# A change to a kernel

A Trainium2 kernel in raw Bass. Each change is traced through the code before it is run; then its result is given, and at the end why.

## The inputs

From the reference program:

~~~python
D_MODEL = 1024
BATCH = 1
SEQ = 512
DEPTH = 1
HEAD_DIM = 64
N_ATTN_HEADS = 8
ATTN_WIDTH = N_ATTN_HEADS * HEAD_DIM
N_CONV_GROUPS = 8
CONV_WIDTH = D_MODEL - ATTN_WIDTH
CONV_K = 3
IN_WIDTH = 3 * ATTN_WIDTH + 3 * CONV_WIDTH
DILATED_BRANCHES = ((128, 1), (512, 4), (2048, 16))
MAX_HALF = max(w // 2 for w, _ in DILATED_BRANCHES)
Q_BLOCK = 128
N_EXPERTS = 32
TOP_K = 4
D_FF = D_MODEL
SWIGLU_ALPHA = 1.702
SWIGLU_LIMIT = 7.0
EXPERT_BLOCK = 256
RMS_EPS = 1e-5
NEG_INF = -1e30
kernel_name = "hybrid_dilated_attn_shortconv_moe_encoder"
_drawn_inputs = setup_inputs
def setup_inputs(seed: int = 0) -> dict:
    key = jax.random.key(seed)
    ks = jax.random.split(key, 16)
    f32 = jnp.float32
    def gain(k, n):
        return jnp.ones((DEPTH, n), f32) + 0.02 * jax.random.normal(k, (DEPTH, n), f32)
    return {
        "x": jax.random.normal(ks[0], (BATCH, SEQ, D_MODEL), f32),
        "mix_norm_g": gain(ks[1], D_MODEL),
        "w_in": jax.random.normal(ks[2], (DEPTH, D_MODEL, IN_WIDTH), f32) * D_MODEL ** -0.5,
        "conv_w": jax.random.normal(ks[3], (DEPTH, CONV_K, CONV_WIDTH), f32) * CONV_K ** -0.5,
        "attn_out_norm_g": gain(ks[4], ATTN_WIDTH),
        "conv_out_norm_g": gain(ks[5], CONV_WIDTH),
        "w_out": jax.random.normal(ks[6], (DEPTH, D_MODEL, D_MODEL), f32) * D_MODEL ** -0.5,
        "ffn_norm_g": gain(ks[7], D_MODEL),
        "w_router": jax.random.normal(ks[8], (DEPTH, D_MODEL, N_EXPERTS), f32) * D_MODEL ** -0.5,
        "b_router": 0.01 * jax.random.normal(ks[9], (DEPTH, N_EXPERTS), f32),
        "w_gate_up": jax.random.normal(ks[10], (DEPTH, N_EXPERTS, D_MODEL, 2 * D_FF), f32) * D_MODEL ** -0.5,
        "b_gate_up": 0.01 * jax.random.normal(ks[11], (DEPTH, N_EXPERTS, 2 * D_FF), f32),
        "w_down": jax.random.normal(ks[12], (DEPTH, N_EXPERTS, D_FF, D_MODEL), f32) * D_FF ** -0.5,
        "b_down": 0.01 * jax.random.normal(ks[13], (DEPTH, N_EXPERTS, D_MODEL), f32),
        "final_norm_g": jnp.ones((D_MODEL,), f32) + 0.02 * jax.random.normal(ks[14], (D_MODEL,), f32),
    }
def setup_inputs(seed=0):
    import zlib
    import numpy as np
    out = dict(_drawn_inputs(seed))
    spreads = {}
    factors = {'b_gate_up': 8.0, 'b_down': 8.0, 'final_norm_g': 2.873}
    for name, (base, spread) in spreads.items():
        noise = np.random.default_rng([zlib.crc32(name.encode()), seed]).standard_normal(out[name].shape)
        drawn = base * np.exp(spread * noise) if base else spread * noise
        out[name] = __import__('jax').numpy.asarray(drawn.astype(out[name].dtype))
    for name, factor in factors.items():
        out[name] = (out[name] * factor).astype(out[name].dtype)
    return out
~~~

## The kernel

This version passes the check below. Parts that the changes do not touch are left out, as marked.

~~~python
from contextlib import ExitStack
import math
import concourse.bass as bass
from concourse import mybir
P = 128
F32 = mybir.dt.float32
F32R = mybir.dt.float32r
I32 = mybir.dt.int32
U32 = mybir.dt.uint32
ALU = mybir.AluOpType
ACT = mybir.ActivationFunctionType
AX = mybir.AxisListType
SEQ, D_MODEL = 512, 1024
TT = SEQ // P
KD = D_MODEL // P
HEADS, HEAD_DIM = 8, 64
# ... lines 17 to 21 left out
D_FF = D_MODEL
EPS = 1e-5
LIMIT, ALPHA = 7.0, 1.702
CHUNK = 2048
RAW_FRONT, SPLIT_FRONT = 4, 2
RAW = 12
GU_CHUNKS = D_MODEL // P
DN_CHUNKS = D_FF // (2 * P)
JOB = GU_CHUNKS + DN_CHUNKS
IN_FLIGHT = 3
BODY = 1
TURNS = BODY * JOB // RAW
FIRST = 2
TILE = 96
# ... lines 36 to 41 stand in the diff
NONE = 65535
MASKED = -1e30
def front_chunks():
# ... lines 45 to 53 left out
def build(nc, x, mix_norm_g, w_in, conv_w, attn_out_norm_g, conv_out_norm_g, w_out, ffn_norm_g,
          w_router, b_router, w_gate_up, b_gate_up, w_down, b_down, final_norm_g, out):
    chunks = front_chunks()
    N_IN = len(chunks)
    N_FRONT = N_IN + D_MODEL // (2 * P)
    tiles_of = [TT if c[0] == "v" else 2 for c in chunks]
    first_tile = [sum(tiles_of[:i]) for i in range(N_IN + 1)]
# ... lines 61 to 63 left out
    ctx = ExitStack()
    def sb(name, shape, dt=F32):
        return ctx.enter_context(nc.sbuf_tensor(name, shape, dt))
    def sem(name):
        return ctx.enter_context(nc.semaphore(name))
    def overlay(offset, *tensors):
        with ExitStack() as c:
            if offset:
                c.enter_context(nc.sbuf_tensor(f"before_{tensors[0][0]}", [P, offset // 4], F32))
            got = [c.enter_context(nc.sbuf_tensor(n, s, d)) for n, s, d in tensors]
        return got if len(got) > 1 else got[0]
    with ctx:
        raw01 = sb("raw01", [P, RAW_FRONT, CHUNK])
        with ExitStack() as front_only:
            hi01 = front_only.enter_context(nc.sbuf_tensor("hi01", [P, SPLIT_FRONT, CHUNK], F32R))
            lo01 = front_only.enter_context(nc.sbuf_tensor("lo01", [P, SPLIT_FRONT, CHUNK], F32R))
# ... lines 80 to 100 left out
        w_r = sb("w_r", [P, KD, E])
        b_r = sb("b_r", [P, E])
        K, W = 1024, 896
        merged = overlay(0, ("merged", [P, KD, SEQ], F32))
        sq_x = overlay(0, ("sq_x", [P, D_MODEL], F32))
        xnT_hi, xnT_lo = overlay(16 * K, ("xnT_hi", [P, KD, SEQ], F32R), ("xnT_lo", [P, KD, SEQ], F32R))
        qk_hi, qk_lo = overlay(48 * K, ("qk_hi", [P, 2, 2, SEQ], F32R), ("qk_lo", [P, 2, 2, SEQ], F32R))
        v_sb = overlay(64 * K, ("v_sb", [P, TT, AW], F32))
        x_sb = overlay(64 * K, ("x_sb", [P, TT, D_MODEL], F32))
        probs, pT = overlay(80 * K, ("probs", [P, TT, SEQ], F32), ("pT", [P, 2, TT, SEQ], F32))
        diff, step4, step16, seen, seen_b, seen_c = overlay(
            80 * K, ("diff", [P, W], I32), ("step4", [P, W], I32), ("step16", [P, W], I32),
            ("seen", [P, W], F32), ("seen_b", [P, W], F32), ("seen_c", [P, W], F32))
        absd, log_m, bias_h, gb_sb, gc_sb, u_sb, z_sb, sq_sb, tap = overlay(
            104 * K, ("absd", [P, W], F32), ("log_m", [P, W], F32), ("bias_h", [P, 2, W], F32),
            ("gb_sb", [P, SEQ], F32), ("gc_sb", [P, SEQ], F32), ("u_sb", [P, 2, SEQ], F32),
            ("z_sb", [P, SEQ + 2], F32), ("sq_sb", [P, 2, SEQ], F32), ("tap", [P, SEQ], F32))
        mT_hi, mT_lo = overlay(16 * K, ("mT_hi", [P, KD, SEQ], F32R), ("mT_lo", [P, KD, SEQ], F32R))
        x1 = overlay(48 * K, ("x1", [P, TT, D_MODEL], F32))
        x1T = overlay(64 * K, ("x1T", [P, KD, SEQ], F32))
        xn = x1
        sq_x1 = overlay(126 * K, ("sq_x1", [P, D_MODEL], F32))
        pick_1, chosen_p = overlay(64 * K, ("pick_1", [P, TT, TILE], F32), ("chosen_p", [P, TT, TOPK, E], F32))
        pick, iota_n = overlay(28 * K, ("pick", [P, TT, TILE], F32), ("iota_n", [P, TILE], F32))
        empty = overlay(88 * K, ("empty", [P, ROWS // P * 4], U32))
        (logits, top_v, top_i, top_f, gexp, gsum, chosen, mask, rank, dest_f, dest, entry,
         iota_e, base_e, before, cnt_f, token, token_1) = overlay(
            92 * K, ("logits", [P, TT, E], F32), ("top_v", [P, TT, 8], F32), ("top_i", [P, TT, 8], U32),
# ... lines 129 to 133 left out
            ("token", [P, TT], F32), ("token_1", [P, TT], F32))
        raw_b = overlay(32 * K, ("raw_b", [P, 2, CHUNK], F32))
        raw_f = overlay(0, ("raw_f", [P, 2, CHUNK], F32))
# ... lines 137 to 148 stand in the diff
        params_loaded = sem("params_loaded")
        g_mix_loaded = sem("g_mix_loaded")
        front_loaded = [sem(f"front_loaded{i}") for i in range(RAW_FRONT)]
# ... lines 152 to 186 left out
        b_gu_loaded, b_dn_loaded = sem("b_gu_loaded"), sem("b_dn_loaded")
        b_gu_spread, b_dn_spread = sem("b_gu_spread"), sem("b_dn_spread")
        w_loaded = [sem(f"w_loaded{i}") for i in range(RAW)]
        w_used = sem("w_used")
        gather_list_loaded, x_gathered = sem("gather_list_loaded"), sem("x_gathered")
        x_got_cleared = sem("x_got_cleared")
# ... lines 193 to 199 stand in the diff
        sum_loaded = [sem(f"sum_loaded{t}") for t in range(TT)]
        ss_f_ready, var_f_ready, std_f_ready = sem("ss_f_ready"), sem("var_f_ready"), sem("std_f_ready")
        rstd_f_ready, out_ready, out_stored = sem("rstd_f_ready"), sem("out_ready"), sem("out_stored")
        def raw_slot(m):
            for ring in (raw01, raw_a, raw_d, raw_b, raw_e, raw_c):
                if m < ring.shape[1]:
                    return ring[:, m, :]
                m -= ring.shape[1]
        def gu_chunk(n, i):
            return i if n == 0 else n * JOB - DN_CHUNKS + i
        def dn_chunk(n, i):
            return n * JOB + 2 * GU_CHUNKS + i
        def last_dn_chunk(i):
            return FIRST * JOB - DN_CHUNKS + i
        def later(first, b, step):
            return first if isinstance(b, int) and b == 0 else b * step + first
        assert BODY * JOB == TURNS * RAW
        def expert(j):
            return j % E if isinstance(j, int) else j & (E - 1)
        def round_(j):
            return j // E if isinstance(j, int) else j >> (E.bit_length() - 1)
        def fixed(eng, value):
            return value if isinstance(value, int) else eng.snap(eng.to_reg(value))
        def job_no(eng, n, b):
            return fixed(eng, later(n, b, BODY))
        def turns_of(eng, b):
            return [fixed(eng, later(16 * (turn + 1), b, 16 * TURNS)) for turn in range(TURNS + 2)]
        def is_split(i):
            return next(c[0] for n, c in enumerate(chunks) if i < first_tile[n + 1]) == "qk"
        def conv_tile(c):
            return [t for i in range(N_IN) if chunks[i][0] == "conv" for t in range(first_tile[i], first_tile[i + 1])][c]
# ... lines 231 to 234 left out
        def first_half(ring, n):
            return ring[:, 0, :].rearrange("p (k two n) -> p k two n", k=KD, two=2)[:, :, n, :]
        def bodies(eng):
            eng.wait_ge(extra_ready, 1)
            extra = eng.value_load(extra_sb[0:1, 0:1], min_val=0, max_val=ROUNDS - 1)
            jobs = extra * E + (E - FIRST + BODY - 1)
            return eng.snap(jobs if BODY == 1 else (jobs * 171) >> 9)
        def wait_used(eng, s):
            if s < N_IN:
                eng.wait_ge(proj_ready, first_tile[s + 1])
            elif (s - N_IN) % 2 == 0:
                eng.wait_ge(mix_half_used, (s - N_IN) // 2 + 1)
            else:
                eng.wait_ge(mix_ready, 2 * TT * ((s - N_IN) // 2 + 1))
        block = ctx.enter_context(nc.Block())
        @block.sync
        def _(sp):
            for t in range(TT):
                sp.dma_start(x_sb[:, t, :], x[0, t * P:(t + 1) * P, :]).then_inc(x_loaded[t], 16)
            w_in_v = w_in[0].rearrange("(k p) n -> p k n", p=P)
            for s in range(N_FRONT):
                if s >= RAW_FRONT:
                    sp.wait_ge(front_hi, s - RAW_FRONT + 1)
                    sp.wait_ge(front_lo, s - RAW_FRONT + 1)
                slot = raw01[:, s % RAW_FRONT, :]
                for n in range(2):
                    if s < N_IN:
                        c = chunks[s][1 + n]
                        src = w_in_v[:, :, c * P:(c + 1) * P]
                        dst = slot.rearrange("p (k two n) -> p k two n", k=KD, two=2)[:, :, n, :]
                    else:
                        c = 2 * (s - N_IN) + n
                        src, dst = w_out[0, c * P:(c + 1) * P, :], slot[:, n * D_MODEL:(n + 1) * D_MODEL]
                    sp.dma_start(dst, src).then_inc(first_loaded[n] if s == 0 else front_loaded[s % RAW_FRONT], 16)
            def load_gu(e, i, m, b, turns):
                wait_slot(m, b, turns)
# ... lines 271 to 278 stand in the diff
                if m >= RAW:
                    sp.wait_ge(w_used, used)
                    return
                if m < RAW_FRONT:
                    s = N_IN + m
                    sp.wait_ge(front_hi, s + 1)
                    sp.wait_ge(front_lo, s + 1)
                elif m == RAW_FRONT:
                    sp.wait_ge(conv_ready, NC_)
                    sp.wait_ge(sq_attn_summed, NA)
                    sp.wait_ge(sq_conv_summed, NC_)
                    sp.wait_ge(scores_taken, HEADS * TT)
                elif m == RAW_FRONT + 2:
                    sp.wait_ge(lists_emptied, 16)
                elif m == RAW_FRONT + 3:
                    wait_used(sp, N_FRONT - 1)
                elif m == RAW_FRONT + 5:
                    sp.wait_ge(ss_1_ready, TT)
                elif m == RAW_FRONT + 6:
                    sp.wait_ge(router_ready, TT)
            def job(n, b=0):
                j, turns = job_no(sp, n, b), turns_of(sp, b)
                e, before_e = fixed(sp, expert(j)), fixed(sp, expert(j - 1))
                for i in range(GU_CHUNKS):
                    load_gu(e, i, gu_chunk(n, i), b, turns)
                for i in range(DN_CHUNKS):
                    load_dn(before_e, i, dn_chunk(n - 1, i), b, turns)
            for i in range(GU_CHUNKS):
                load_gu(0, i, i, 0, turns_of(sp, 0))
            job(1)
            count = bodies(sp)
            with sp.Fori(0, count) as b:
                for n in range(FIRST, FIRST + BODY):
                    job(n, b)
            turns = turns_of(sp, count)
            last_e = fixed(sp, expert(later(FIRST - 1, count, BODY)))
            for i in range(DN_CHUNKS):
                load_dn(last_e, i, last_dn_chunk(i), count, turns)
            sp.wait_ge(extra_ready, 1)
            sp.wait_ge(lists_ready, 16 * TT * TOPK)
            sp.dma_start(g_fin_row[:, :], final_norm_g.partition_broadcast(P)).then_inc(g_fin_loaded, 16)
            stored, used = (fixed(sp, later(FIRST * n, count, BODY * n)) for n in (16, JOB))
            sp.wait_ge(y_stored, stored)
            sp.wait_ge(w_used, used)
            for t in range(TT):
                sp.dma_start(raw01[:, t, 0:D_MODEL], sum_rows[t * P:(t + 1) * P, :]).then_inc(sum_loaded[t], 16)
            for t in range(TT):
                sp.wait_ge(out_ready, t + 1)
                sp.dma_start(out[0, t * P:(t + 1) * P, :], raw01[:, t, 0:D_MODEL]).then_inc(out_stored, 16)
            sp.wait_ge(out_stored, 16 * TT)
        @block.gpsimd
        def _(pool):
# ... lines 331 to 359 left out
            def bias(h):
# ... lines 361 to 363 left out
                made(pool.tensor_scalar(bias_h[:, h % 2, :], absd[:, :], -slope * HEAD_DIM ** 0.5, None, ALU.mult))
                pool.tensor_tensor(bias_h[:, h % 2, :], bias_h[:, h % 2, :], log_m[:, :], ALU.add)\
                    .then_inc(bias_ready, 1)
            bias(0)
            per_p = [(g_merge[:, 0:NA], attn_out_norm_g[0].rearrange("(k p) -> p k", p=P)),
                     (g_merge[:, NA:KD], conv_out_norm_g[0].rearrange("(k p) -> p k", p=P)),
# ... lines 370 to 373 left out
                     (g_ffn_row[:, :], ffn_norm_g[0].partition_broadcast(P)),
                     (b_r[:, :], b_router[0].partition_broadcast(P)),
# ... lines 376 to 378 left out
            def convolve(c):
                dst = merged[:, NA + c, :]
                pool.wait_ge(proj_taken, conv_tile(CONV_DONE[c]) + 1)
                made(pool.tensor_tensor(z_sb[:, 1:SEQ + 1], gc_sb[:, :], u_sb[:, c % 2, :], ALU.mult))
                made(pool.tensor_scalar(dst, z_sb[:, 0:SEQ], conv_c[:, 0, c:c + 1], None, ALU.mult))
                for i in (1, 2):
                    made(pool.tensor_scalar(tap[:, :], z_sb[:, i:SEQ + i], conv_c[:, i, c:c + 1], None, ALU.mult))
                    made(pool.tensor_tensor(dst, dst, tap[:, :], ALU.add))
                pool.tensor_tensor(dst, dst, gb_sb[:, :], ALU.mult).then_inc(conv_ready, 1)
# ... lines 388 to 393 left out
            for c in range(1, NC_):
                convolve(c)
            pool.wait_ge(scores_ready, HEADS * TT)
            for t in range(TT):
                pool.dma_start(x1[:, t, :], x[0, t * P:(t + 1) * P, :]).then_inc(x_again, 16)
            pool.wait_ge(pair_ready, NA)
            made(pool.memset(empty[:, :], NONE))
            pool.dma_start(lists.rearrange("(p r) c -> p (r c)", p=P), empty[:, :]).then_inc(lists_emptied, 16)
            pool.iota(iota_e[:, :], pattern=[[1, E]], base=0, channel_multiplier=0,
                      allow_small_or_imprecise_dtypes=True).then_inc(consts_made, 1)
            pool.iota(base_e[:, :], pattern=[[LIST, E]], base=0, channel_multiplier=0,
# ... lines 405 to 417 left out
            for t in range(2, TT):
                pool.wait_ge(xn_scaled, t + 1)
                pool.tensor_tensor(xn[:, t, :], xn[:, t, :], g_ffn_row[:, :], ALU.mult).then_inc(xn_pool_ready, 1)
            last_token = pool.to_reg(SEQ - 1)
            def list_row(j):
                return fixed(pool, expert(j) * LIST + round_(j) * TILE)
            def load_list(dst, row, done):
                pool.dma_start(dst[0:TILE, :], lists[bass.ds(row, TILE), :]).then_inc(done, 16)
            def gather(j):
                row, lists_, turned = list_row(j), fixed(pool, j * 16 - 16), fixed(pool, j * 2)
                pool.wait_ge(x_gathered, j * 16 - 16)
                load_list(gather_list, row, gather_list_loaded)
                pool.wait_ge(xn_stored, 16 * TT)
                pool.wait_ge(gather_list_loaded, lists_)
                pool.wait_ge(got_turned, turned)
                gather_rows()
            def gather_rows():
                pool.indirect_dma_start(out=x_got[0:TILE, :], out_offset=None, in_=xn_rows,
                                        in_offset=bass.IndirectOffsetOnAxis(ap=gather_list[0:TILE, 0:1], axis=0),
                                        bounds_check=last_token, oob_is_err=False).then_inc(x_gathered, 16)
            def scatter(j, after):
                pool.wait_ge(y_ready, fixed(pool, j + 1))
                then = after()
                pool.wait_ge(x1_stored, 16 * TT)
                pool.wait_ge(lists_ready, 16 * TT * TOPK)
                pool.indirect_dma_start(out=sum_rows, in_=y_out[0:TILE, :], in_offset=None,
                                        out_offset=bass.IndirectOffsetOnAxis(ap=scatter_list[0:TILE, 0:1], axis=0),
# ... lines 445 to 454 stand in the diff
                load_list(scatter_list, row, scatter_list_loaded)
            pool.wait_ge(x_got_cleared, 1)
            pool.wait_ge(xn_stored, 16 * TT)
# ... lines 458 to 461 left out
            pool.wait_ge(entry_made, 1)
            pool.wait_ge(entry_ready, 1)
            for n in range(TT * TOPK):
# ... lines 465 to 472 stand in the diff
                gather(j + 1)
                if n > 1:
# ... lines 475 to 486 stand in the diff
            with pool.Fori(0, count) as b:
                for n in range(FIRST, FIRST + BODY):
                    job(n, b)
            end = fixed(pool, later(FIRST, count, BODY))
            dn_loads = fixed(pool, later(FIRST * 16, count, BODY * 16))
            row = scatter(end - 2, lambda: list_row(end - 1))
            pool.wait_ge(b_dn_loaded, dn_loads)
            load_scatter_list(end - 1, row)
            spread_dn()
            stored = scatter(end - 1, lambda: fixed(pool, end * 16))
# ... lines 497 to 499 left out
        def _(act):
# ... lines 501 to 512 left out
            def split_front(s):
                act.wait_ge(front_loaded[s % RAW_FRONT], front_loads(s))
                if s >= SPLIT_FRONT:
                    wait_used(act, s - SPLIT_FRONT)
                act.activation(hi01[:, s % SPLIT_FRONT, :], raw01[:, s % RAW_FRONT, :], ACT.Copy)\
                   .then_inc(front_hi, 1)
# ... lines 519 to 536 left out
            for s in range(3):
                for n in range(tiles_of[s]):
                    take(s, n)
                if s < 2:
                    split_front(s + 2)
# ... lines 542 to 553 left out
            for h in range(HEADS):
# ... lines 555 to 557 left out
                split_front(s + 1)
                act.wait_ge(max_ready, h + 1)
                for t in range(TT):
                    act.activation(probs[:, t, :], probs[:, t, :], ACT.Exp, bias=neg_max[:, h * TT + t:h * TT + t + 1],
                                   scale=HEAD_DIM ** -0.5, accum_out=den[:, h * TT + t:h * TT + t + 1])\
# ... lines 563 to 570 left out
                    square_conv((h - 5) // 2)
            take(N_IN - 2, 1)
            take_pair(NA - 1)
            split_front(N_IN)
# ... lines 575 to 587 stand in the diff
            def split_merged(k):
                if k >= NA:
                    act.wait_ge(conv_ready, k - NA + 1)
                act.activation(mT_hi[:, k, :], merged[:, k, :], ACT.Copy, scale=g_merge[:, k:k + 1])\
# ... lines 592 to 595 left out
            split_front(N_IN + 1)
            square_conv(3)
            for k in range(NA, KD):
                split_merged(k)
            act.wait_ge(var_g_ready, 1)
            act.activation(std_g, std_g, ACT.Sqrt).then_inc(std_g_ready, 1)
            act.wait_ge(probs_turned, HEADS * TT)
            load_bias_gu(0)
            load_bias_dn(0)
            split_front(N_IN + 2)
            split_front(N_IN + 3)
            def square_x1(t):
                act.wait_ge(mix_taken, TT * 2 + 2 * t + 2)
                act.dma_start(sum_rows[t * P:(t + 1) * P, :], x1[:, t, :]).then_inc(x1_stored, 16)
                if t:
                    act.wait_ge(ss_1_ready, t)
                act.activation(sq_x1[:, :], x1[:, t, :], ACT.Square, accum_out=ss_1[:, t:t + 1])\
# ... lines 613 to 631 left out
            for t in range(TT):
                act.activation(xn[:, t, :], x1[:, t, :], ACT.Copy, scale=rstd_1[:, t:t + 1]).then_inc(xn_scaled, 1)
# ... lines 634 to 641 left out
            def turned(j, dst, bank_ready, ready):
                for g in range(2):
                    act.wait_ge(bank_ready, j * 2 + (g + 1))
                    act.activation(dst[:, g * TT:(g + 1) * TT, :].rearrange("p k n -> p (k n)"), bank[6 + g][:, 0:TT * TILE],
                                   ACT.Copy).then_inc(ready, 1)
            def sigmoid(j):
# ... lines 648 to 654 stand in the diff
                act.activation(y_out[0:TILE, :], y_out[0:TILE, :], ACT.Copy,
                               scale=scatter_list[0:TILE, 1:2].bitcast(F32)).then_inc(y_ready, 1)
            turned(0, xT, got_turned, xT_ready)
            sigmoid(0)
            def job(n, b=0):
                j = job_no(act, n, b)
                load_bias_gu(j)
# ... lines 662 to 668 stand in the diff
            job(1)
            count = bodies(act)
            with act.Fori(0, count) as b:
                for n in range(FIRST, FIRST + BODY):
                    job(n, b)
# ... lines 674 to 680 stand in the diff
                act.wait_ge(sum_loaded[t], 16)
                if t:
                    act.wait_ge(ss_f_ready, t)
                act.activation(y_out[:, :], raw01[:, t, 0:D_MODEL], ACT.Square, accum_out=ss_f[:, t:t + 1])\
# ... lines 685 to 688 left out
        def _(dve):
# ... lines 690 to 701 left out
            dve.scalar_tensor_tensor(absd[:, :], absd[:, :], -1.0, absd[:, :], ALU.mult, ALU.max)\
               .then_inc(bits_ready, 1)
            for t in range(TT):
                dve.wait_ge(ss_x_ready, t + 1)
                dve.tensor_scalar(std_x[:, t:t + 1], ss_x[:, t:t + 1], 1.0 / D_MODEL, EPS, ALU.mult, ALU.add)\
# ... lines 707 to 710 left out
                dve.tensor_scalar(x_sb[:, t, :], x_sb[:, t, :], rstd_x[:, t:t + 1], None, ALU.mult)\
                   .then_inc(x_scaled, 1)
            def split_front(s):
                dve.wait_ge(front_hi, s + 1)
                dve.wait_ge(front_loaded[s % RAW_FRONT], front_loads(s))
                if s >= SPLIT_FRONT:
                    wait_used(dve, s - SPLIT_FRONT)
                dve.tensor_tensor(lo01[:, s % SPLIT_FRONT, :], raw01[:, s % RAW_FRONT, :],
                                  hi01[:, s % SPLIT_FRONT, :], ALU.subtract).then_inc(front_lo, 1)
# ... lines 720 to 726 left out
            for k in range(KD):
                dve.wait_ge(xnT_hi_ready, k + 1)
                dve.scalar_tensor_tensor(xnT_lo[:, k, :], bank[k][:, :], g_mix[:, k:k + 1], xnT_hi[:, k, :],
                                         ALU.mult, ALU.subtract).then_inc(xnT_lo_ready, 1)
# ... lines 731 to 756 left out
            for h in range(HEADS):
# ... lines 758 to 768 left out
                cols = slice(h * TT, (h + 1) * TT)
# ... lines 770 to 776 left out
                for t in range(TT):
                    dve.tensor_scalar(probs[:, t, :], probs[:, t, :], rden[:, h * TT + t:h * TT + t + 1], None,
                                      ALU.mult).then_inc(probs_ready, 1)
# ... lines 780 to 789 left out
            def split_merged(k):
                dve.wait_ge(mT_hi_ready, k + 1)
                dve.scalar_tensor_tensor(mT_lo[:, k, :], merged[:, k, :], g_merge[:, k:k + 1], mT_hi[:, k, :],
                                         ALU.mult, ALU.subtract).then_inc(mT_lo_ready, 1)
# ... lines 794 to 800 left out
            dve.tensor_reduce(ss_g, bank[7][:, 0:TT * KD].rearrange("p (t g k) -> p t g k", t=TT, g=2),
                                  AX.X, ALU.add).then_inc(sums_taken, 1)
            dve.wait_ge(sums_taken, 1)
            dve.tensor_scalar(std_g, ss_g, 1.0 / AW, EPS, ALU.mult, ALU.add).then_inc(var_g_ready, 1)
# ... lines 805 to 808 left out
            for t in range(TT):
                for n in range(2):
                    dve.wait_ge(mix_ready, 2 * t + n + 1)
                    dst = x1[:, t, n * 512:(n + 1) * 512]
                    dve.scalar_tensor_tensor(dst, bank[2 * t + n][:, :], rstd_g[:, 2 * t:2 * t + 1], dst,
                                             ALU.mult, ALU.add).then_inc(mix_taken, 1)
# ... lines 815 to 818 left out
            def add_conv(t):
                for n in range(2):
# ... lines 821 to 823 left out
                    dve.scalar_tensor_tensor(dst, bank[2 * t + n][:, :], rstd_g[:, 2 * t + 1:2 * t + 2], dst,
                                             ALU.mult, ALU.add).then_inc(mix_taken, 1)
# ... lines 826 to 838 left out
            dve.tensor_scalar(std_1, ss_1, 1.0 / D_MODEL, EPS, ALU.mult, ALU.add).then_inc(var_1_ready, 1)
# ... lines 840 to 856 left out
            def gain_xn(t):
                dve.wait_ge(xn_scaled, t + 1)
                dve.tensor_tensor(xn[:, t, :], xn[:, t, :], g_ffn_row[:, :], ALU.mult).then_inc(xn_dve_ready, 1)
# ... lines 860 to 863 left out
            did(dve.tensor_tensor(rank[:, :, :], bank[1][:, 0:TT * E].rearrange("p (t e) -> p t e", t=TT),
                                  base_e[:, :].unsqueeze(1).to_broadcast([P, TT, E]), ALU.add))
            dve.wait_ge(iota_n_made, 1)
            for t in range(TT):
                dve.tensor_scalar(pick[:, t, :], iota_n[:, :], rank[:, t, 0:1], mask[:, t, 0:1],
                                  ALU.is_equal, ALU.mult).then_inc(pick_ready, 1)
            gain_xn(1)
            dve.tensor_tensor(token_1[:, :], token[:, :], mask[:, :, 1], ALU.mult).then_inc(pick_1_ready, 1)
            for t in range(TT):
                dve.tensor_scalar(pick_1[:, t, :], iota_n[:, :], float(LIST), rank[:, t, 1:2],
                                  ALU.add, ALU.is_equal).then_inc(pick_1_ready, 1)
            for t in range(TT):
                did(dve.tensor_tensor(chosen_p[:, t, :, :], chosen[:, t, :, :],
                                      rank[:, t, :].unsqueeze(1).to_broadcast([P, TOPK, E]), ALU.mult))
            dve.wait_ge(places_1_ready, 1)
            dve.tensor_scalar(gather_list[0:TILE, 0:1], bank[4][0:TILE, 0:1], float(NONE), None, ALU.add)\
               .then_inc(list_1_ready, 1)
            did(dve.tensor_reduce(dest_f[:, :], chosen_p[:, :, :, :].rearrange("p t k e -> p (t k) e"), AX.X, ALU.add))
            did(dve.tensor_copy(dest[:, :], dest_f[:, :]))
            dve.wait_ge(gate_exp_ready, 1)
            did(dve.tensor_reduce(gsum[:, 0, :], gexp[:, :, :], AX.X, ALU.add))
            did(dve.reciprocal(gsum[:, 1, :], gsum[:, 0, :]))
            dve.wait_ge(entry_made, 1)
            for t in range(TT):
                ins = dve.tensor_scalar(entry[:, t * TOPK:(t + 1) * TOPK, 1].bitcast(F32), gexp[:, t, :],
                                        gsum[:, 1, t:t + 1], None, ALU.mult)
            ins.then_inc(entry_ready, 1)
            dve.wait_ge(counts_ready, 1)
            did(dve.tensor_reduce(cnt_f[:, 0:1], bank[5][:, 0:E], AX.X, ALU.max))
            did(dve.tensor_scalar(cnt_f[:, 1:2], cnt_f[:, 0:1], float(TILE), None, ALU.is_gt))
            for r in range(2, ROUNDS):
# ... lines 895 to 956 stand in the diff
                dve.wait_ge(ss_f_ready, t + 1)
                dve.tensor_scalar(std_f[:, t:t + 1], ss_f[:, t:t + 1], 1.0 / D_MODEL, EPS, ALU.mult, ALU.add)\
                   .then_inc(var_f_ready, 1)
# ... lines 960 to 962 left out
                row = raw01[:, t, 0:D_MODEL]
                dve.scalar_tensor_tensor(row, row, rstd_f[:, t:t + 1], g_fin_row[:, :], ALU.mult, ALU.mult)\
                   .then_inc(out_ready, 1)
        @block.tensor
        def _(pe):
# ... lines 968 to 971 left out
            for t in range(TT):
# ... lines 973 to 975 left out
                for k in range(KD):
# ... lines 977 to 979 left out
            def project(s, n, first=0, last=KD):
# ... lines 981 to 987 left out
                hi = hi01[:, s % 2, :].rearrange("p (k n) -> p k n", k=KD)
                lo = lo01[:, s % 2, :].rearrange("p (k n) -> p k n", k=KD)
                for k in range(first, last):
                    if i == 0:
                        pe.wait_ge(xnT_lo_ready, k + 1)
                    if chunks[s][0] == "v":
                        cols = slice(n * P, (n + 1) * P)
                        ins = product(bank[i % 2][:, 0:2 * P], xnT_hi[:, k, cols], xnT_lo[:, k, cols],
                                      hi[:, k, :], lo[:, k, :], k == 0, k == KD - 1)
                    else:
                        cols = slice(n * P, (n + 1) * P)
# ... lines 999 to 1073 left out
            for half in range(2):
                if half == 0:
                    pe.wait_ge(proj_taken, first_tile[N_IN])
                    pe.wait_ge(pair_taken, NA)
                for c in range(2):
# ... lines 1079 to 1083 left out
                    for t in range(TT):
                        for n in range(2):
# ... lines 1086 to 1094 left out
                            for i in range(2):
                                k, q, cols = 4 * half + 2 * c + i, slice(t * P, (t + 1) * P), \
# ... lines 1097 to 1111 left out
            for t in range(TT):
                pe.wait_ge(mask_ready, t + 1)
                ins = pe.matmul(bank[1][:, t * E:(t + 1) * E], before[:, :], mask[:, t, :], start=t == 0, stop=t == TT - 1)
                if t < TT - 1:
                    pe.matmul(bank[1][:, (t + 1) * E:TT * E], ones[:, :],
                              mask[:, t, :].unsqueeze(1).to_broadcast([P, TT - 1 - t, E]), start=False, stop=False)
# ... lines 1118 to 1123 left out
            for t in range(TT):
# ... lines 1125 to 1129 left out
                for k in range(KD):
# ... lines 1131 to 1141 left out
            def transpose_got(j):
                pe.wait_ge(x_gathered, j * 16)
                turn(x_got, got_turned)
            def turn(src, done):
                for g in range(2):
                    for k in range(TT):
                        ins = pe.transpose(bank[6 + g][:, k * TILE:(k + 1) * TILE],
# ... lines 1149 to 1167 stand in the diff
                w = raw_slot(m % RAW)
                for h in range(2):
                    k = 2 * i + h
                    first, last = k == 0, k == KD - 1
                    for r in range(GROUPS):
                        bank_, cols = bank[4 + r // 2], slice(r % 2 * QUARTER, (r % 2 + 1) * QUARTER)
                        at = h * D_MODEL + r * QUARTER
                        for c in range(GROUPS):
                            pe.matmul(bank_[c * GROUP:(c + 1) * GROUP, cols], aT[:, k, c * GROUP:(c + 1) * GROUP],
                                      w[:, at:at + QUARTER], start=first and r % 2 == 0, stop=last and r > 0)
                        at = h * D_MODEL + GROUPS * QUARTER
                        ins = pe.matmul(bank_[TILE:P, cols], aT[:, k, r * GROUP:(r + 1) * GROUP],
                                        w[:, at:at + QUARTER], start=first and r % 2 == 0, stop=last and r > 0)
                ins.then_inc(w_used, 1)
# ... lines 1182 to 1185 left out
            def job(n, b=0):
                j, turns = job_no(pe, n, b), turns_of(pe, b)
                pe.wait_ge(gu_taken, j)
                pe.wait_ge(xT_ready, j * 2 + 2)
# ... lines 1190 to 1198 stand in the diff
                for i in range(DN_CHUNKS):
                    m = dn_chunk(n - 1, i)
                    down(m, i, turns[m // RAW])
            job(1)
            count = bodies(pe)
            with pe.Fori(0, count) as b:
# ... lines 1205 to 1213 stand in the diff
_INS = ['x', 'mix_norm_g', 'w_in', 'conv_w', 'attn_out_norm_g', 'conv_out_norm_g', 'w_out', 'ffn_norm_g',
        'w_router', 'b_router', 'w_gate_up', 'b_gate_up', 'w_down', 'b_down', 'final_norm_g']
_OUTS = [((1, SEQ, D_MODEL), 'float32')]
# ... lines 1217 to 1233 left out
~~~

## The check

Each version is built for the chip and then run in the instruction-level simulator with its race detector on. The run must end, and the outputs must be finite and agree with the reference within bounds. A version can fail by a data race, a semaphore race, a deadlock, NaN or inf, wrong values, a read of memory that it has not written, or a refusal by the build. The simulator fills memory that was never written with NaN and refuses most reads of bytes that still belong to an earlier tile.

## Change 1, to the kernel above

~~~diff
--- before.py
+++ after.py
@@ -36,6 +36,7 @@
 GROUP = 32
 GROUPS = TILE // GROUP
 QUARTER = D_MODEL // 4
+COLS = P // GROUP
 ROUNDS = -(-SEQ // TILE)
 LIST = (ROUNDS + 1) * TILE
 ROWS = E * LIST
@@ -137,12 +138,16 @@
         xT, aT, x_got = overlay(16 * K, ("xT", [P, KD, TILE], F32), ("aT", [P, KD, TILE], F32),
                                 ("x_got", [P, D_MODEL], F32))
         gate_in, lin_in, sig_in = overlay(
-            48 * K, ("gate_in", [P, D_FF], F32), ("lin_in", [P, D_FF], F32), ("sig_in", [P, D_FF], F32))
+            48 * K, ("gate_in", [P, GROUPS, QUARTER], F32), ("lin_in", [P, GROUPS, QUARTER], F32),
+            ("sig_in", [P, GROUPS, QUARTER], F32))
         y_out, raw_c, raw_d = overlay(64 * K, ("y_out", [P, D_MODEL], F32), ("raw_c", [P, 2, CHUNK], F32),
                                       ("raw_d", [P, 1, CHUNK], F32))
-        b_bc, raw_a, raw_e = overlay(98 * K, ("b_bc", [P, 3 * D_FF], F32), ("raw_a", [P, 2, CHUNK], F32),
+        b_dn, b_row, b_gu, raw_a, raw_e = overlay(98 * K, ("b_dn", [P, 2 * D_FF], F32), ("b_row", [P, 2, QUARTER], F32),
+                                     ("b_gu", [P, 2, QUARTER], F32), ("raw_a", [P, 2, CHUNK], F32),
                                      ("raw_e", [P, 1, CHUNK], F32))
         g_fin_row = overlay(92 * K, ("g_fin_row", [P, D_MODEL], F32))
+        with ExitStack() as expert_banks:
+            gu_bank = expert_banks.enter_context(nc.psum_tensor("gu_bank", [P, GROUPS, 512], F32))
         bank = [ctx.enter_context(nc.psum_tensor(f"bank{i}", [P, 512], F32)) for i in range(8)]
         x_loaded = [sem(f"x_loaded{t}") for t in range(TT)]
         x_again = sem("x_again")
@@ -193,7 +198,7 @@
         got_turned, xT_ready = sem("got_turned"), sem("xT_ready")
         gu_taken, gate_clamped, lin_clamped = sem("gu_taken"), sem("gate_clamped"), sem("lin_clamped")
         sig_ready, lin_gated, act_ready = sem("sig_ready"), sem("lin_gated"), sem("act_ready")
-        act_turned, aT_ready = sem("act_turned"), sem("aT_ready")
+        aT_ready = sem("aT_ready")
         y_taken, y_ready = sem("y_taken"), sem("y_ready")
         scatter_list_loaded, y_stored = sem("scatter_list_loaded"), sem("y_stored")
         g_fin_loaded = sem("g_fin_loaded")
@@ -271,8 +276,8 @@
                 sp.dma_start(raw_slot(m % RAW), w_gate_up[0, e, i * P:(i + 1) * P, :]).then_inc(w_loaded[m % RAW], 16)
             def load_dn(e, i, m, b, turns):
                 wait_slot(m, b, turns)
-                sp.dma_start(raw_slot(m % RAW).rearrange("p (i n) -> p i n", i=2),
-                             w_down[0, e, 2 * i * P:2 * (i + 1) * P, :].rearrange("(i p) n -> p i n", p=P))\
+                sp.dma_start(raw_slot(m % RAW),
+                             w_down[0, e].rearrange("(p i h) n -> i p (h n)", p=P, i=DN_CHUNKS)[i])\
                   .then_inc(w_loaded[m % RAW], 16)
             def wait_slot(m, b, turns):
                 used = fixed(sp, later(m - (RAW - 1), b, BODY * JOB)) if m >= RAW else 0
@@ -445,10 +450,8 @@
                                         bounds_check=last_token, oob_is_err=False,
                                         compute_op=ALU.add).then_inc(y_stored, 16)
                 return then
-            def spread_gu():
-                pool.partition_broadcast(b_bc[:, 0:2 * D_FF], b_bc[0:1, 0:2 * D_FF]).then_inc(b_gu_spread, 1)
             def spread_dn():
-                pool.partition_broadcast(b_bc[:, 2 * D_FF:3 * D_FF], b_bc[0:1, 2 * D_FF:3 * D_FF]).then_inc(b_dn_spread, 1)
+                pool.partition_broadcast(b_dn[:, 0:D_FF], b_dn[0:1, 0:D_FF]).then_inc(b_dn_spread, 1)
             def load_scatter_list(j, row):
                 if not (isinstance(j, int) and j == 0):
                     pool.wait_ge(y_stored, j * 16)
@@ -465,8 +468,6 @@
                 pool.indirect_dma_start(out=lists, out_offset=bass.IndirectOffsetOnAxis(ap=dest[:, n:n + 1], axis=0),
                                         in_=entry[:, n, :], in_offset=None, bounds_check=last_place,
                                         oob_is_err=False).then_inc(lists_ready, 16)
-            pool.wait_ge(b_gu_loaded, 16)
-            spread_gu()
             pool.wait_ge(lists_ready, 16 * TT * TOPK)
             def job(n, b=0):
                 j = job_no(pool, n, b)
@@ -475,12 +476,9 @@
                     dn_loads = scatter(j - 2, lambda: fixed(pool, j * 16))
                 else:
                     dn_loads = j * 16
-                gu_loads = fixed(pool, j * 16 + 16)
                 pool.wait_ge(b_dn_loaded, dn_loads)
-                pool.wait_ge(b_gu_loaded, gu_loads)
                 row = list_row(j - 1)
                 spread_dn()
-                spread_gu()
                 load_scatter_list(j - 1, row)
             job(1)
             count = bodies(pool)
@@ -575,13 +573,14 @@
             square_conv(2)
             def load_bias_gu(j):
                 if not (isinstance(j, int) and j == 0):
-                    act.wait_ge(gu_taken, j)
-                act.dma_start(b_bc[0:1, 0:2 * D_FF], b_gate_up[0, bass.ds(fixed(act, expert(j)), 1), :])\
+                    act.wait_ge(b_gu_spread, j)
+                row = b_gate_up[0, bass.ds(fixed(act, expert(j)), 1), :]
+                act.dma_start(b_row[0:P:GROUP, :, :], row.rearrange("o (two q n) -> (o q) two n", two=2, q=COLS))\
                    .then_inc(b_gu_loaded, 16)
             def load_bias_dn(j):
                 if not (isinstance(j, int) and j == 0):
                     act.wait_ge(y_taken, j)
-                act.dma_start(b_bc[0:1, 2 * D_FF:3 * D_FF], b_down[0, bass.ds(fixed(act, expert(j)), 1), :])\
+                act.dma_start(b_dn[0:1, 0:D_FF], b_down[0, bass.ds(fixed(act, expert(j)), 1), :])\
                    .then_inc(b_dn_loaded, 16)
             wait_used(act, N_IN - 1)
             act.wait_ge(params_loaded, 16 * 9)
@@ -648,7 +647,7 @@
                 act.wait_ge(gate_clamped, j + 1)
                 if not (isinstance(j, int) and j == 0):
                     act.wait_ge(act_ready, j)
-                act.activation(sig_in[0:TILE, :], gate_in[0:TILE, :], ACT.Sigmoid, scale=ALPHA).then_inc(sig_ready, 1)
+                act.activation(sig_in[:, :, :], gate_in[:, :, :], ACT.Sigmoid, scale=ALPHA).then_inc(sig_ready, 1)
             def scale_y(j):
                 act.wait_ge(scatter_list_loaded, j * 16 + 16)
                 act.wait_ge(y_taken, j + 1)
@@ -662,7 +661,6 @@
                 if n > 1:
                     scale_y(j - 2)
                     load_bias_dn(j - 1)
-                turned(j - 1, aT, act_turned, aT_ready)
                 turned(j + 1, xT, got_turned, xT_ready)
                 sigmoid(j)
             turned(1, xT, got_turned, xT_ready)
@@ -674,7 +672,6 @@
             end = fixed(act, later(FIRST, count, BODY))
             scale_y(end - 2)
             load_bias_dn(end - 1)
-            turned(end - 1, aT, act_turned, aT_ready)
             scale_y(end - 1)
             act.activation(std_f[:, 0:1], ss_1[:, 0:1], ACT.Sqrt)
             for t in range(TT):
@@ -895,62 +892,74 @@
                 did(dve.scalar_tensor_tensor(cnt_f[:, 1:2], cnt_f[:, 0:1], float(r * TILE), cnt_f[:, 1:2],
                                              ALU.is_gt, ALU.add))
             dve.tensor_copy(extra_sb[:, :], cnt_f[:, 1:2]).then_inc(extra_ready, 1)
+            def spread_gu():
+                dve.stream_shuffle(b_gu[:, :, :], b_row[:, :, :], [0] * GROUP).then_inc(b_gu_spread, 1)
             def clamp(j, used):
                 dve.wait_ge(b_gu_spread, j + 1)
                 dve.wait_ge(w_used, used)
                 if isinstance(j, int) and j == 0:
                     dve.wait_ge(xn_stored, 16 * TT)
                 else:
-                    dve.wait_ge(act_turned, j * 2)
-                for n in range(2):
-                    cols = slice(n * 512, (n + 1) * 512)
-                    dve.tensor_tensor(gate_in[0:TILE, cols], bank[n][0:TILE, :], b_bc[0:TILE, cols], ALU.add)
-                dve.tensor_tensor(lin_in[0:TILE, 0:512], bank[2][0:TILE, :], b_bc[0:TILE, D_FF:D_FF + 512], ALU.add)
-                for g in range(GROUPS):
-                    ins = dve.tensor_tensor(lin_in[g * GROUP:(g + 1) * GROUP, 512:1024], bank[g][TILE:P, :],
-                                            b_bc[TILE:P, D_FF + 512:2 * D_FF], ALU.add)
-                ins.then_inc(gu_taken, 1)
+                    dve.wait_ge(aT_ready, j)
+                gate_b, lin_b = (b_gu[:, n, :].unsqueeze(1).to_broadcast([P, GROUPS, QUARTER]) for n in range(2))
+                dve.tensor_tensor(gate_in[:, :, :], gu_bank[:, :, 0:QUARTER], gate_b, ALU.add)
+                dve.tensor_tensor(lin_in[:, :, :], gu_bank[:, :, QUARTER:2 * QUARTER], lin_b, ALU.add)\
+                   .then_inc(gu_taken, 1)
                 dve.wait_ge(gu_taken, j + 1)
-                dve.tensor_scalar(gate_in[0:TILE, :], gate_in[0:TILE, :], LIMIT, None, ALU.min).then_inc(gate_clamped, 1)
-                dve.tensor_scalar(lin_in[0:TILE, :], lin_in[0:TILE, :], LIMIT, -LIMIT, ALU.min, ALU.max)\
+                dve.tensor_scalar(gate_in[:, :, :], gate_in[:, :, :], LIMIT, None, ALU.min).then_inc(gate_clamped, 1)
+                dve.tensor_scalar(lin_in[:, :, :], lin_in[:, :, :], LIMIT, -LIMIT, ALU.min, ALU.max)\
                    .then_inc(lin_clamped, 1)
             def gate(j):
                 dve.wait_ge(gate_clamped, j + 1)
                 dve.wait_ge(lin_clamped, j + 1)
-                dve.scalar_tensor_tensor(lin_in[0:TILE, :], lin_in[0:TILE, :], 1.0, gate_in[0:TILE, :],
+                dve.scalar_tensor_tensor(lin_in[:, :, :], lin_in[:, :, :], 1.0, gate_in[:, :, :],
                                          ALU.add, ALU.mult)\
                    .then_inc(lin_gated, 1)
                 dve.wait_ge(lin_gated, j + 1)
                 dve.wait_ge(sig_ready, j + 1)
-                dve.tensor_tensor(lin_in[0:TILE, :], lin_in[0:TILE, :], sig_in[0:TILE, :], ALU.mult).then_inc(act_ready, 1)
+                dve.tensor_tensor(lin_in[:, :, :], lin_in[:, :, :], sig_in[:, :, :], ALU.mult).then_inc(act_ready, 1)
+            def turn_act(j, used):
+                dve.wait_ge(act_ready, j + 1)
+                if not (isinstance(j, int) and j == 0):
+                    dve.wait_ge(w_used, used)
+                dve.transpose(aT[:, :, :].rearrange("p k (r t) -> p k r t", r=GROUPS),
+                              lin_in[:, :, :].rearrange("p r (f k) -> p k r f", k=KD)).then_inc(aT_ready, 1)
             def take_y(j, used):
                 dve.wait_ge(b_dn_spread, j + 1)
                 dve.wait_ge(w_used, used)
                 if not (isinstance(j, int) and j == 0):
                     dve.wait_ge(y_stored, j * 16)
                 places = [(bank[4], 0), (bank[4], QUARTER), (bank[5], 0)]
-                dve.tensor_tensor(y_out[0:TILE, 0:512], bank[4][0:TILE, :], b_bc[0:TILE, 2 * D_FF:2 * D_FF + 512], ALU.add)
+                dve.tensor_tensor(y_out[0:TILE, 0:512], bank[4][0:TILE, :], b_dn[0:TILE, 0:512], ALU.add)
                 dve.tensor_tensor(y_out[0:TILE, 512:768], bank[5][0:TILE, 0:QUARTER],
-                                  b_bc[0:TILE, 2 * D_FF + 512:2 * D_FF + 768], ALU.add)
+                                  b_dn[0:TILE, 512:768], ALU.add)
                 for g, (bank_, col) in enumerate(places):
                     ins = dve.tensor_tensor(y_out[g * GROUP:(g + 1) * GROUP, 768:1024], bank_[TILE:P, col:col + QUARTER],
-                                            b_bc[TILE:P, 2 * D_FF + 768:3 * D_FF], ALU.add)
+                                            b_dn[TILE:P, 768:1024], ALU.add)
                 ins.then_inc(y_taken, 1)
+            dve.wait_ge(b_gu_loaded, 16)
+            spread_gu()
             clamp(0, GU_CHUNKS)
             gate(0)
+            turn_act(0, 0)
+            dve.wait_ge(b_gu_loaded, 32)
+            spread_gu()
             def job(n, b=0):
                 j = job_no(dve, n, b)
-                if n > 1:
-                    take_y(j - 2, later(dn_chunk(n - 2, DN_CHUNKS - 1) + 1, b, BODY * JOB))
                 clamp(j, later(gu_chunk(n, GU_CHUNKS - 1) + 1, b, BODY * JOB))
                 gate(j)
+                done = fixed(dve, later(dn_chunk(n - 1, DN_CHUNKS - 1) + 1, b, BODY * JOB))
+                gu_loads = fixed(dve, j * 16 + 32)
+                turn_act(j, done)
+                dve.wait_ge(b_gu_loaded, gu_loads)
+                take_y(j - 1, done)
+                spread_gu()
             job(1)
             count = bodies(dve)
             with dve.Fori(0, count) as b:
                 for n in range(FIRST, FIRST + BODY):
                     job(n, b)
             end = fixed(dve, later(FIRST, count, BODY))
-            take_y(end - 2, later(FIRST * JOB - DN_CHUNKS, count, BODY * JOB))
             take_y(end - 1, later(FIRST * JOB, count, BODY * JOB))
             dve.wait_ge(g_fin_loaded, 16)
             for t in range(TT):
@@ -1149,19 +1158,15 @@
                                            src[0:TILE, (g * TT + k) * P:(g * TT + k + 1) * P],
                                            ident[0:TILE, 0:TILE])
                     ins.then_inc(done, 1)
-            def turn_act(j):
-                pe.wait_ge(act_ready, j + 1)
-                turn(lin_in, act_turned)
             def gate_up(m, i, loads):
                 pe.wait_ge(w_loaded[m % RAW], loads)
                 w = raw_slot(m % RAW)
                 first, last = i == 0, i == GU_CHUNKS - 1
+                w = w.rearrange("p (two q n) -> p q two n", two=2, q=COLS)
                 for r in range(GROUPS):
-                    for c in range(GROUPS):
-                        pe.matmul(bank[r][c * GROUP:(c + 1) * GROUP, :], xT[:, i, c * GROUP:(c + 1) * GROUP],
-                                  w[:, r * 512:(r + 1) * 512], start=first, stop=last)
-                    ins = pe.matmul(bank[r][TILE:P, :], xT[:, i, r * GROUP:(r + 1) * GROUP], w[:, 1536:2048],
-                                    start=first, stop=last)
+                    for c in range(COLS):
+                        ins = pe.matmul(gu_bank[c * GROUP:(c + 1) * GROUP, r, :], xT[:, i, r * GROUP:(r + 1) * GROUP],
+                                        w[:, c], start=first, stop=last)
                 ins.then_inc(w_used, 1)
             def down(m, i, loads):
                 pe.wait_ge(w_loaded[m % RAW], loads)
@@ -1190,9 +1195,7 @@
                 for i in range(GU_CHUNKS):
                     m = gu_chunk(n, i)
                     gate_up(m, i, turns[m // RAW])
-                    if i == 3:
-                        turn_act(j - 1)
-                pe.wait_ge(aT_ready, j * 2)
+                pe.wait_ge(aT_ready, j)
                 transpose_got(j + 1)
                 if n > 1:
                     pe.wait_ge(y_taken, j - 1)
@@ -1205,9 +1208,8 @@
                 for n in range(FIRST, FIRST + BODY):
                     job(n, b)
             end, turns = fixed(pe, later(FIRST, count, BODY)), turns_of(pe, count)
-            turn_act(end - 1)
             pe.wait_ge(y_taken, end - 1)
-            pe.wait_ge(aT_ready, end * 2)
+            pe.wait_ge(aT_ready, end)
             for i in range(DN_CHUNKS):
                 m = last_dn_chunk(i)
                 down(m, i, turns[m // RAW])
~~~

### Trace

1. The diff in order.
- `COLS = 4` is added.
- `gate_in`, `lin_in` and `sig_in` become [P, 3, 256] at 48K. `b_bc` splits into `b_dn`, `b_row` and `b_gu`.
- `gu_bank` [P, 3, 512] is allocated in PSUM before `bank`.
- `act_turned` is dropped.
- `load_dn` changes its row order.
- The pool loses `spread_gu` and its `b_gu_loaded` waits; `spread_dn` works on `b_dn`.
- ACT's `load_bias_gu` writes `b_row[0:P:GROUP]` and waits on `b_gu_spread`. `load_bias_dn` targets `b_dn`.
- `sigmoid` covers all 128 partitions, and both `turned(..., aT, ...)` calls go.
- DVE gains `spread_gu` and `turn_act`, a new `clamp`, and a new order in `job`.
- PE loses `turn_act`, `gate_up` changes its tiling, and the waits become `aT_ready` j and end.

2. Space. Is anything moved onto live bytes? `b_dn` takes 8K (98-106K), `b_row` 2K (106-108K) and `b_gu` 2K (108-110K). That is the 12K of the old `b_bc`, so `raw_a` still starts at 110K. The activations take 3 x 3K = 9K in place of 12K, and lie inside `x1` (48-64K). `clamp(0)` waits `xn_stored` 16*TT, and `sigmoid(0)` follows it through `gate_clamped`.

3. Old owners of `b_row` and `b_gu`. `absd` is 104-107.5K and `log_m` 107.5-111K. Does a load land while the pool still reads them in `bias`? The old `load_bias_dn(0)` wrote 106-110K of partition 0 at the same place in ACT, after `probs_turned`. The reading instructions cover all partitions, so what ordered partition 0 orders 32, 64 and 96 too. DVE's write of `b_gu` follows `dve.wait_ge(b_gu_loaded, 16)`, hence the same point. The shuffle also reads partitions that no bias load wrote, but those bytes were filled as `absd` and `log_m`, and mask `[0] * GROUP` takes only the first partition of each quadrant.

4. `gate_up`. `w` viewed as p q two n makes `w[:, c]` the gate columns 256c.. and linear columns 1024+256c.., 512 in all. The output is one bank on quadrant c. `start=first` clears that bank and quadrant only, and each (r, c) pair has its own region. The 3-D moving operand beside a 2-D output has a counterpart in the mask matmul with `to_broadcast`. So `gate_in[32c+t, r, n]` is feature 256c+n of token 32r+t. The bias on quadrant c is `two*1024 + 256c + n`, which agrees. Each DVE add takes one PSUM input, legal by the Trainium skill's PSUM page, whose companion page on advanced details allows several banks in one instruction.

5. `turn_act` values. The input block (k, r) in quadrant c holds `lin_in[32c+t, r, 8f+k]`. Transposed, partition p = 32c+f holds feature 256c+8f+k = 8p+k at token 32r+t. `load_dn` puts row 8p+2i+h at partition p, column h*1024+n, and `down` uses k = 2i+h, so both sides name 8p+k. The values match. The VectorE page gives 32x32 blocks as exactly what this transpose does.

6. `aT` reuse. For job n, `done` is dn_chunk(n-1, 3)+1 = 12n+8. At n=1 it is 20, the end of down(0) (16-19). At n=2 it is 32, after chunks 28-31. So `turn_act(j)` writes only after down(j-1) has read. PE waits `aT_ready` j, which DVE reached in the preceding job. `clamp(j)` waits `aT_ready` j before it overwrites `lin_in`. No cycle arises here.

7. `y_taken`. DVE job j now runs `take_y(j-1)`, and PE job j needs `y_taken` >= j-1, the take of the previous DVE job. For j=2, `take_y(1)` needs `y_stored` 16, from scatter(0) in pool job 2, fed by ACT's `scale_y(0)` in ACT job 2, which needs `y_taken` 1 from DVE job 1. That is satisfiable. The tail `take_y(end-1)` would then be a second take of the last expert: job j=end-1 takes end-2, and the tail takes end-1, so in fact each is taken once.

8. Bias handshake, first trips. ACT issues `load_bias_gu(0)` in the front, and `load_bias_gu(j)` at the head of each job j, adding 16 each.
- DVE waits 16, spreads (`b_gu_spread` 1), clamps, gates and turns, then `wait_ge(b_gu_loaded, 32)`. ACT job 1 waits `b_gu_spread` 1 and loads row 1, so 32 arrives. The second spread gives 2.
- DVE job 1 waits `gu_loads = j*16 + 32` = 48, which is the load of row 2 in ACT job 2. That load needs `b_gu_spread` 2, already there, and ACT job 1 finished: `turned(2)` and `sigmoid(1)`, both fed before DVE's wait. It passes.

9. Middle trip, j=10. DVE waits 192, twelve loads, rows 0 to 11; row 11 is loaded by ACT job 11. ACT job 10 must end first. It needs `y_taken` 9, from `take_y(8)` in DVE job 9, then `got_turned` for 11 and `gate_clamped` 11, all before DVE's wait. It passes.

10. Last trip. Let the last job be j = end-1. DVE waits (end-1)*16 + 32 = 16*(end+1). ACT has issued row 0 and rows 1 to end-1, that is `end` loads, total 16*end. Does anything after ACT's loop issue one more? The tail is `scale_y(end - 2)`, `load_bias_dn(end - 1)`, `scale_y(end - 1)`, then the final square work; no `load_bias_gu(end)`. With 32 experts and no extra round, end=32: the last wait wants 528 and the semaphore stops at 512.

11. Could a hidden line supply the missing 16? The old code waited `j*16 + 16` for row j in job j, and load j comes from job j. The ACT lines around the loop are printed or in the hunks through to `sum_loaded`. A hidden earlier load would have made that count loose and spread wrong rows. Both engines take the same `bodies` count, so the trips are equal.

12. Consequence. DVE stops before `take_y(end-2)`. ACT's `scale_y(end-2)` waits `y_taken` end-1, the pool's scatter waits `y_ready`, PE's tail waits `y_taken` end-1, and SP waits `y_stored`. Nothing restores progress.

13. Remaining places. The DMA into `b_row[0:P:GROUP]` steps partitions in dim 0 only, which the DMA page allows. The merge of (o q) with o=1 in the source rearrangement is a builder matter that the Trainium skill does not settle. `load_bias_gu` waits `b_gu_spread` j, so two bias loads never share the semaphore in flight.

14. Weighing. Layouts, banks and reuse agree. The unmatched wait of the last job is certain on every schedule. A build refusal over the stepped or rearranged operands is only possible. The forecast is a hang in the last loop trip, on `b_gu_loaded`.

Verdict before the run: it deadlocks (chance of passing: 4 in 100).

### Result

The version read memory that it had not written, or went out of bounds.

~~~text
RuntimeError: Attempt to read data for sbuf tensor b_row (id: 113) accessed memory that's potentially conflicting with
  - absd (line 74, 
~~~

## Trying a fix

The message, cut after "(line 74,", refuses a read of `b_row` whose bytes still belong to `absd`. `absd` starts at 104K and is 3.5K long, so it ends at 107.5K; the change puts `b_row` at 106-108K. `load_bias_gu` now writes only partitions 0, 32, 64 and 96, yet `dve.stream_shuffle(b_gu[:, :, :], b_row[:, :, :], ...)` reads all 128. The mask selects values but does not narrow the operand, so step 3 was wrong to excuse it. A repair must write all of `b_row` before load 0, after `probs_turned`. ACT can do so from `g_merge` and wait for it before the DMA. The hang of step 10 stands behind it: the last wait wants one load more than is issued, so ACT's tail needs `load_bias_gu(end)` before `scale_y(end - 2)`.

~~~diff
--- before.py
+++ after.py
@@ -199,5 +199,5 @@
         gu_taken, gate_clamped, lin_clamped = sem("gu_taken"), sem("gate_clamped"), sem("lin_clamped")
         sig_ready, lin_gated, act_ready = sem("sig_ready"), sem("lin_gated"), sem("act_ready")
-        aT_ready = sem("aT_ready")
+        aT_ready, b_row_filled = sem("aT_ready"), sem("b_row_filled")
         y_taken, y_ready = sem("y_taken"), sem("y_ready")
         scatter_list_loaded, y_stored = sem("scatter_list_loaded"), sem("y_stored")
@@ -600,4 +600,8 @@
             act.activation(std_g, std_g, ACT.Sqrt).then_inc(std_g_ready, 1)
             act.wait_ge(probs_turned, HEADS * TT)
+            act.activation(b_row[:, :, :].rearrange("p two (a k) -> p (two a) k", k=KD),
+                           g_merge[:, :].unsqueeze(1).to_broadcast([P, 2 * QUARTER // KD, KD]),
+                           ACT.Copy).then_inc(b_row_filled, 1)
+            act.wait_ge(b_row_filled, 1)
             load_bias_gu(0)
             load_bias_dn(0)
@@ -671,4 +675,5 @@
                     job(n, b)
             end = fixed(act, later(FIRST, count, BODY))
+            load_bias_gu(end)
             scale_y(end - 2)
             load_bias_dn(end - 1)
~~~

The fill gives every byte of `b_row` to that tile with finite values, and its wait orders load 0 after it. The tail load waits `b_gu_spread` end, which the job before the last supplies, and brings `b_gu_loaded` to 16*(end+1). The one added semaphore replaces `act_turned`. Risks are the broadcast view as an ACT input, the hidden placement of `g_merge`, and a fault in the transpose or banks that the early stop hid. Passing is more likely than not. Chance of passing: 72 in 100.

The patched version passed the check.

The run confirms both edits together, with neither tested alone; the patched version was not run on a chip. "must write all of `b_row` before load 0" is too strong: a load that broadcast each row over its quadrant would also serve. The fill only quiets the check, since the shuffle discards what it adds. The tail `load_bias_gu(end)` cures the hang, at the price of one load and spread that no `clamp` uses.

## Why change 1 failed

The deciding rule is the stated check: most reads of bytes that still belong to an earlier tensor are refused, this shuffle's too, although its mask discards them. Before the change `pool.partition_broadcast` took `b_bc[0:1, ...]` as its source, the partition that the load had written. From the code, a chip would not be harmed by this read (not run), because mask `[0] * GROUP` takes the first partition of each quadrant.

The hang has its own rule: a wait for a count needs that many increments from somewhere. The old bias waits asked for `j*16 + 16`, which the loads up to row j supply; the change asked for one load further.

The trace in hindsight. Step 3 went wrong. It saw that "the shuffle also reads partitions that no bias load wrote", then closed with "those bytes were filled as `absd` and `log_m`". It assumed that any earlier write satisfies the check, which asks under which tensor the bytes were written.

Step 14 also left this read out of its ranking. It is met at the first `spread_gu()`, before any loop, so it precedes the last-trip wait.

The hang of steps 10 to 12 follows from the printed counts: 16 × (end + 1) wanted, 16 × end given. No run shows it, because the first run stopped earlier and the patched version already holds the tail load that supplies the missing 16. Step 7's phrase about "a second take of the last expert" is false as first put; the same sentence corrects it.

To carry over. When any instruction reads a buffer laid over older tensors, compare all that its source operand covers, partitions and columns, with what was written under that buffer's own name. For most reads, bytes left by the older tensor do not count for the checker, even if the mask discards them.
